# mLSTM layer, then gated linear attention layer, with residuals and norms

A Trainium2 kernel in Tile, and a series of changes to it. Each change is traced through the code, then its result is given.

The kernel builds a list of jobs, and `run_jobs` emits them in order: weight chunks are loaded ahead, split into high and low F32R halves on the Scalar and Vector engines, and multiplied on the Tensor engine with three matmuls per product. Loads go into three raw tiles counted by `n["live"]`, or into "home" tiles of tag t5 gated by `HLA`; `steps` and `later` slot element-wise work between the products. `manual_schedule` keeps the Tensor, Scalar and Vector engines in code order, while the framework supplies semaphores and gives each tile its slot at its first write. The output projection of the second layer uses seven block products P1 to P7, whose sums grow in the PSUM tiles bank["a"], bank["c"] and bank["d"]. `row_done` normalises each block of 128 rows, adds the residual read back from x1_d and stores it.

## The inputs

The reference program's inputs, by name, type and shape:

~~~text
x: float32 [1, 512, 1024]
pre_norm_w: float32 [2, 1024]
post_norm_w: float32 [2, 1024]
m_w_in: float32 [1, 1024, 4096]
m_conv_w: float32 [1, 4, 2048]
m_conv_b: float32 [1, 2048]
m_wq: float32 [1, 4, 512, 512]
m_wk: float32 [1, 4, 512, 512]
m_wv: float32 [1, 4, 512, 512]
m_w_gate: float32 [1, 6144, 8]
m_b_gate: float32 [1, 8]
m_norm_w: float32 [1, 2048]
m_skip: float32 [1, 2048]
m_w_out: float32 [1, 2048, 1024]
g_w_in: float32 [1, 1024, 6160]
g_w_gate_up: float32 [1, 16, 1024]
g_b_gate: float32 [1, 1024]
g_norm_w: float32 [1, 2048]
g_w_out: float32 [1, 2048, 1024]
~~~

## The kernel

This version passes the check below. Parts that the changes do not touch are left out, as marked.

~~~python
from contextlib import ExitStack
import numpy as np
import concourse.bass as bass
import concourse.tile as tile
from concourse import mybir
from concourse._compat import with_exitstack
F32 = mybir.dt.float32
F32R = mybir.dt.float32r
I32 = mybir.dt.int32
AF = mybir.ActivationFunctionType
ALU = mybir.AluOpType
AX = mybir.AxisListType
P = 128
T = 512
D = 1024
E = 2048
KD = D // P
KE = E // P
NH = 4
HT = 4
EPS = 1e-6
NEG = -1.0e30
OFF = [0, 512, 896, 1152]
WID = [512, 384, 256, 128]
SW = 1280
PV_PRE = 0
PV_POST = 16
PV_CW = 32
PV_CB = 96
PV_MNW = 112
PV_SKIP = 128
PV_GB = 144
PV_GNW = 152
PV_BI = 168
PV_BF = 169
NPV = 170
MAX_HALF = 32.0
NT2 = 59
LA = 3
FLA = 2
HLA = 3
NRAW = 3
def exact_scores(nc, A, G, qraw, kraw, sq, masks, tmps, pss, mm, lvl_masks):
    for i in range(2):
        nc.sync.dma_start(masks[i], lvl_masks[i])
    e, sc = tmps
    for h in range(NH):
        nc.vector.memset(A[h], 0.0)
        for lv, half in enumerate([256, 128, 64, 32, 16, 8, 4, 2, 1, 0]):
            for i in range(2):
                g, q, k = (z[2 * h + i] for z in (G, qraw, kraw))
                if half == 0:
                    nc.vector.tensor_copy(sq[i], q)
                    nc.vector.tensor_copy(sq[2 + i], k)
                    continue
                gb = g.rearrange("p (b t) -> p b t", t=2 * half)
                nc.vector.tensor_sub(e.rearrange("p (b t) -> p b t", t=2 * half), gb,
                                     gb[:, :, half - 1:half].broadcast_to(list(gb.shape)))
                nc.scalar.activation(e, e, AF.Abs)
                nc.scalar.activation(e, e, AF.Exp, scale=-1.0 / 16)
                nc.vector.tensor_mul(sq[i], q, e)
                nc.vector.tensor_mul(sq[2 + i], k, e)
            if half >= P:
                for sb in range(4):
                    s0 = sb * P
                    if s0 % (2 * half) >= half:
                        continue
                    t0 = s0 - s0 % (2 * half) + half
                    ps = pss[sb % 2]
                    for i in range(2):
                        mm(ps[:, 0:half], sq[2 + i][:, s0:s0 + P], sq[i][:, t0:t0 + half], i == 0, i == 1)
                    a0 = OFF[sb] + t0 - s0
                    nc.scalar.mul(A[h][:, a0:a0 + half], ps[:, 0:half], 1.0 / 16)
                continue
            m = masks[(lv - 2) // 4][:, (lv - 2) % 4 * P:((lv - 2) % 4 + 1) * P]
            for sb in range(4):
                ps = pss[sb % 2]
                sl = slice(sb * P, (sb + 1) * P)
                for i in range(2):
                    mm(ps[:, 0:P], sq[2 + i][:, sl], sq[i][:, sl], i == 0, i == 1)
                nc.scalar.mul(sc[:, sl], ps[:, 0:P], 1.0 / 16)
                nc.vector.copy_predicated(A[h][:, OFF[sb]:OFF[sb] + P], m, sc[:, sl])
@with_exitstack
def tile_mlstm_gla(ctx, tc, xT, pvec, cst, wg, wgv, w_min, w_qk, w_v, w_mout,
                   w_gqk, w_gr, w_gu, w_gv, w_gz, w_gout, pw, lvl_masks, out):
    nc = tc.nc
    cp = ctx.enter_context(tc.tile_pool(name="cp", bufs=1))
    wp = ctx.enter_context(tc.tile_pool(name="wp", bufs=3))
    tp = ctx.enter_context(tc.tile_pool(name="tp", bufs=1))
    dp = ctx.enter_context(tc.tile_pool(name="dp", bufs=1, space=bass.MemoryType.DRAM))
    pp = ctx.enter_context(tc.tile_pool(name="pp", bufs=1, space=bass.MemoryType.PSUM))
    ctx.enter_context(tc.manual_schedule(engines={mybir.EngineType.PE, mybir.EngineType.Activation,
                                                  mybir.EngineType.DVE}))
    def t2(name, dt=F32):
        return tp.tile([P, T], dt, tag="t2", bufs=NT2, name=name)
    def t2s(name, n, dt=F32):
        return [t2(f"{name}{i}", dt) for i in range(n)]
    def t5(name, dt=F32):
        return tp.tile([P, SW], dt, tag="t5", bufs=7, name=name)
    def psum(name):
        return pp.tile([P, T], F32, tag="ps", bufs=8, name=name)
    def mm(out, lhsT, rhs, start, stop, more=False):
        nc.tensor.matmul(out, lhsT=lhsT, rhs=rhs, start=start, stop=stop, skip_group_check=more)
    HALF = [slice(0, T // 2), slice(T // 2, T)]
    FULL = slice(0, T)
    table = [None]
    def use(name):
        if table[0] != name:
            nc.scalar.preload_act_table_set(name)
            table[0] = name
    LNEXP, SILU = "natural_log_exp_and_others", "silu_and_others"
    def split(hi, lo, src):
        nc.scalar.copy(hi, src)
        nc.vector.tensor_sub(lo, src, hi.bitcast(F32))
    jobs, laters, steps, spare = [], [], [], []
    def job(fn, *srcs, n=1, b=0, la=LA):
        jobs.append((fn, srcs, n, b, la))
    def later(k, fn):
        laters.append([k, fn])
    def load_raw(src):
        raw = wp.tile([P, 1024], F32, tag="raw", name="raw")
        nc.sync.dma_start(raw, src)
        return raw
    def split_chunk(raw, kind):
        if kind == "ring":
            hi = wp.tile([P, 1024], F32R, tag="whi", bufs=4, name="whi")
            lo = wp.tile([P, 1024], F32R, tag="wlo", bufs=4, name="wlo")
        elif kind == "keep":
            hi, lo = t5("khi", F32R)[:, 0:1024], t5("klo", F32R)[:, 0:1024]
        else:
            hi, lo = t2s("khi", 2, F32R), t2s("klo", 2, F32R)
            for i in range(2):
                split(hi[i], lo[i], raw[:, i * T:(i + 1) * T])
            return hi, lo
        split(hi, lo, raw)
        return [hi[:, 0:T], hi[:, T:]], [lo[:, 0:T], lo[:, T:]]
    def part(w, off, n):
        return w[off // T][:, off % T:off % T + n]
    def run_jobs():
        srcs = [x for j in jobs for x in j[1]]
        loads = [(i, x) for i, s in enumerate(srcs) for x in s["loads"]]
        got = [[] for _ in srcs]
        formed, ready = [], []
        n = dict(load=0, live=0)
        def load_some():
            while n["load"] < len(loads):
                i, (ap, home) = loads[n["load"]]
                if home is None and n["live"] == NRAW or home and i > len(ready) + HLA:
                    break
                if home is None:
                    got[i].append(load_raw(ap))
                    n["live"] += 1
                else:
                    got[i].append(home())
                    nc.sync.dma_start(got[i][-1], ap)
                n["load"] += 1
        def form_some():
            while len(formed) < min(len(ready) + 1 + FLA, len(srcs)):
                load_some()
                i = len(formed)
                s = srcs[i]
                if len(got[i]) < len(s["loads"]):
                    break
                formed.append(s["form"](*got[i]) if s["form"] else got[i][0])
                n["live"] -= s["free"][0]
        used = 0
        for fn, ss, steps_n, b, la in jobs:
            used += len(ss)
            while len(ready) < min(used + la, len(srcs)):
                form_some()
                i = len(ready)
                ready.append(split_chunk(formed[i], srcs[i]["kind"]))
                if srcs[i]["after"]:
                    srcs[i]["after"]()
                n["live"] -= srcs[i]["free"][1]
            due = [x for x in laters if x[0] <= 1]
            for x in laters:
                x[0] -= 1
            for x in due:
                laters.remove(x)
                x[1]()
            for _ in range(steps_n):
                if steps:
                    steps.pop(0)()
            for _ in range(b):
                if spare:
                    spare.pop(0)()
            fn(*ready[used - len(ss):used])
        assert not steps and not laters and not spare
        jobs.clear()
    def source(loads, kind="ring", form=None, after=None, free=(0, 1)):
        return dict(loads=loads, kind=kind, form=form, after=after, free=free)
    ring = lambda ap: source([(ap, None)])
    use(SILU)
    xt = t2s("x", KD)
    pv = cp.tile([P, NPV], F32, name="pv")
    nc.scalar.dma_start(pv, pvec)
    def col(i, rows=P):
        return pv[0:rows, i:i + 1]
    raw0 = [wp.tile([P, 1024], F32, tag="raw", name="raw") for _ in range(2)]
    cs = cp.tile([P, 4 * P + 20], F32, name="cs")
    def load_half(i, j):
        sl = slice(j * T, (j + 1) * T)
        nc.sync.dma_start(raw0[i][:, sl], w_min[i][:, sl])
    for k in range(KD):
        nc.sync.dma_start(xt[k], xT[k * P:(k + 1) * P])
        if k < 2:
            load_half(k, 0)
        elif k == 3:
            load_half(0, 1)
            load_half(1, 1)
    nc.sync.dma_start(cs, cst)
    ident = cs[:, 0:P]
    ones_f = cs[:, P:2 * P]
    selg = cs[:, 3 * P:4 * P]
    csr = cp.tile([P, 3 * P + 20], F32R, name="csr")
# ... lines 217 to 220 left out
    epst = cp.tile([P, 1], F32, name="epst")
    nc.vector.memset(epst, EPS)
    tiny = cp.tile([P, 1], F32, name="tiny")
# ... lines 224 to 229 left out
    def rstd_of(accs, n, sl=FULL):
# ... lines 231 to 236 left out
        nc.scalar.activation(rs[:, sl], rs[:, sl], AF.Exp, scale=-0.5)
        return rs
    def add_square(acc, src, sl=FULL, eng=nc.vector):
        sq = t2("sq")
        nc.scalar.square(sq[:, sl], src)
        if acc is None:
            return sq
        eng.tensor_add(acc[:, sl], acc[:, sl], sq[:, sl])
        return acc
    def proj(ps, chunk, rhi, rlo, start=True, stop=True, sl=FULL):
        whi, wlo = chunk
        n = len(rhi)
        for k in range(n):
# ... lines 250 to 252 left out
            mm(ps, wl, rhi[k][:, sl], False, stop and k == n - 1)
    def natural(pss, chunk, base, lhi, llo, total):
        whi, wlo = chunk
        for kk in range(2):
            k = base + kk
# ... lines 258 to 266 left out
    def first_mm(i, k):
        (whi, wlo), ps = first[i], fps[i]
        wh, wl = part(whi, k * P, P), part(wlo, k * P, P)
        mm(ps, wh, ghi[k], k == 0, False)
        mm(ps, wh, glo[k], False, False)
        mm(ps, wl, ghi[k], False, k == KD - 1)
    def split_half(raw, hl, i):
        sl = slice(i * T, (i + 1) * T)
        split(hl[0][:, sl], hl[1][:, sl], raw[:, sl])
    wfirst = [[wp.tile([P, 1024], F32R, tag=t, bufs=4, name=t) for t in ("whi", "wlo")] for _ in range(2)]
# ... lines 277 to 296 left out
    uc_d = dp.tile([KE, P, T], F32, name="uc_d")
    gacc = psum("gacc")
    gcount = [0]
    def gate_add(w, hi, lo):
        for r in (hi, lo):
            mm(gacc[0:16, :], w, r, gcount[0] == 0, False)
            gcount[0] += 1
    vg = cp.tile([P, NH, 4, 8], F32, name="vg")
    vmean = cp.tile([P, 4 * NH], F32, name="vmean")
    def v_gate_load(h, g):
        if g < 2 and h == 0:
            st["wv5", g] = t5("wv")
        st["wv", h, g] = st["wv5", g // 2 % 2][:, g % 2 * T:(g % 2 + 1) * T]
        nc.sync.dma_start(st["wv", h, g], wgv[h, g:g + 1, :].broadcast_to([P, T]))
# ... lines 311 to 319 left out
    def v_gates(h):
        for g in (0, 1, 2, 3):
            v_gate_load(h, g)
        spare.extend([lambda g=g, i=i: v_gate(h, g, i) for g in range(8) for i in range(4)])
    def v_gates_end():
        for h in range(1, NH):
            nc.vector.tensor_add(vg[:, 0], vg[:, 0], vg[:, h])
        for i in range(4):
            mm(gacc[0:8, i * P:(i + 1) * P], vg[:, 0, i, :], ident, False, i == 3)
    A = [None] * NH
    V = [None] * NH
    st = {}
    uh, ul, ch, cl, q, kq = ({} for _ in range(6))
    def u_split(n, src):
        uh[n], ul[n] = t2("uhi", F32R), t2("ulo", F32R)
        split(uh[n], ul[n], src)
# ... lines 336 to 364 left out
    def u_job(n):
        def run(chunk):
            ps = psum("u")
            if n < 4:
                proj(ps, chunk, ghi, glo)
                fps.append(ps)
            else:
                proj(ps, chunk, hhi, hlo)
                u_split(n, ps)
                u_conv(n, ps)
            if n == 2:
                acc = None
                for k in range(KD):
                    acc = add_square(acc, xt[k])
                st["accx"] = acc
                nc.scalar.copy(wgr[:, :, 0:8], wgs)
                nc.vector.tensor_sub(wgr[:, :, 8:16], wgs, wgr[:, :, 0:8].bitcast(F32))
            if n == 3:
                st["rsx"] = rstd_of([st["accx"]], D)
                u_scaled(range(4), fps)
                steps.extend([lambda k=k: h_step((k, k + 1)) for k in range(0, KD, 2)])
# ... lines 386 to 393 left out
    def v_job(h, c):
        def run(chunk):
            if c == 0:
                st["v"] = [psum("v") for _ in range(4)]
            pss = st["v"]
            natural(pss, chunk, 2 * c, [uh[4 * h + i] for i in range(4)], [ul[4 * h + i] for i in range(4)], 4)
            if c == 1:
                later(1, lambda: v_evac(h, pss))
        job(run, ring(w_v[2 * h + c]), n=1, b=4)
    def qk_job(h, which, c):
        d = (q, kq)[which]
        def run(chunk):
            whi, wlo = chunk
            for e in range(2):
                n = 4 * h + 2 * c + e
                ps = psum("qk")
                for k in range(4):
                    wh, wl = part(whi, k * 256 + e * P, P), part(wlo, k * 256 + e * P, P)
                    mm(ps, wh, ch[4 * h + k], k == 0, False)
                    mm(ps, wh, cl[4 * h + k], False, False)
                    mm(ps, wl, ch[4 * h + k], False, k == 3)
                d[n] = t2("qkh", F32R), t2("qkl", F32R)
                split(*d[n], ps)
            def gates():
                for e in range(2):
                    n = 4 * h + 2 * c + e
                    gate_add(wgr[:, 16 * which + n, :], *d[n])
            later(2 if h else 3, gates)
# ... lines 422 to 438 left out
    def z_job(n=1, b=0, early=False):
        i = znext[0]
        znext[0] += 1
        def run(chunk):
            ps = psum("z")
            proj(ps, chunk, *((ghi, glo) if early else (hhi, hlo)))
            def evac():
                zs[i] = t2(f"z{i}")
                if early:
                    nc.vector.tensor_mul(zs[i], ps, st["rsx"])
                else:
                    nc.scalar.copy(zs[i], ps)
                raw_z.append(i)
            later(1, evac)
        job(run, ring(w_min[16 + i]), n=n, b=b)
    def silu_z():
        use(SILU)
        for i in raw_z:
            nc.scalar.activation(zs[i], zs[i], AF.Silu)
        raw_z.clear()
# ... lines 459 to 473 left out
    br = tp.tile([P, T], F32R, tag="br", name="br")
    ac = cp.tile([P, 4 * R16], F32, name="ac")
    g = {}
    def rows(name):
        g[name] = t2(name)[0:R16, :]
        return g[name]
    def gates1():
        v_gates_end()
        nc.vector.memset(br.bitcast(F32), 0.0)
        nc.vector.memset(rows("zr"), 0.0)
        nc.scalar.copy(rows("gs"), gacc[0:16, :])
# ... lines 485 to 516 left out
    S, VS, EM = {}, {}, {}
    def split_scores(h):
        S[h] = t5("shi", F32R), t5("slo", F32R)
        split(*S[h], A[h])
    W = {}
    def decay(h):
        use(LNEXP)
        W[h] = t5("w")
        for sb in range(4):
            ps = psum("dm")
            j = 4 * h + sb
            n = WID[sb]
            mm(ps[:, 0:n], sel_r[0:112, j:j + 1].broadcast_to([112, P]), br[0:112, sb * P:T], True, False)
            mm(ps[:, 0:P], ident_r, mneg_r, False, True)
            nc.scalar.activation(W[h][:, OFF[sb]:OFF[sb] + n], ps[:, 0:n], AF.Exp,
                                 bias=ac[:, sb * R16 + j:sb * R16 + j + 1])
        mps = psum("mps")
        mm(mps, sel_r[0:112, 16 + h:17 + h].broadcast_to([112, P]), br[0:112, :], True, True)
        EM[h] = t2("em")
        nc.scalar.activation(EM[h], mps, AF.Exp, scale=-1.0)
    def weigh(h):
        nc.vector.tensor_mul(A[h], A[h], W[h])
# ... lines 539 to 555 left out
    def m_num(h):
# ... lines 557 to 569 left out
        for vt in range(4):
            attend(NUM[h][vt], h, vt)
            sqs.append(t2("sq"))
            nc.scalar.square(sqs[vt], NUM[h][vt])
            if vt:
# ... lines 575 to 578 left out
    def m_scale(h):
        HC[h] = t2s("hc", 4)
        for vt in range(4):
            n = 4 * h + vt
            nc.vector.scalar_tensor_tensor(HC[h][vt], NUM[h][vt], col(PV_MNW + n), zs[n], op0=ALU.mult, op1=ALU.mult)
    def load_uc(n):
        st["uc", n] = t2("ucr")
        nc.sync.dma_start(st["uc", n], uc_d[n])
    def m_skip(h):
        for vt in range(4):
# ... lines 589 to 601 left out
    def g_rstd(h):
        st["rs", h] = rstd_of([ACC[h]], T)
    def m_y(h, vts):
        for vt in vts:
            nc.vector.tensor_mul(HC[h][vt], HC[h][vt], st["rs", h])
        for vt in vts:
            nc.vector.tensor_add(HC[h][vt], HC[h][vt], zs[4 * h + vt])
    def y_split(h, vts):
        for vt in vts:
            n = 4 * h + vt
            yhi[n], ylo[n] = t2(f"yhi{n}", F32R), t2(f"ylo{n}", F32R)
            split(yhi[n], ylo[n], HC[h][vt])
# ... lines 614 to 628 left out
    def head_steps(h):
# ... lines 630 to 633 left out
        if h + 1 == NH:
            m_y(h, (2, 3))
            y_split(h, range(4))
        else:
            steps.extend([lambda: (split_v(h + 1), m_y(h, (2, 3)), silu_z(), load_uc(4 * h + 4), load_uc(4 * h + 5)),
                          lambda: None,
                          lambda: y_split(h, range(4))])
            if h + 2 < NH:
                steps.append(lambda: (weigh(h + 2), split_scores(h + 2)))
    OUT = {}
    NF = 3
    KP = KD // 2
    def pair(t):
        return t.rearrange("p (a t) -> p a t", a=2)
    def out_full(n, mid=None):
        def run(chunk):
            for half in range(2):
                OUT["ps", n, half] = psum("op")[:, HALF[half]]
                proj(OUT["ps", n, half], chunk, yhi[0:8], ylo[0:8], True, False, HALF[half])
                if mid and half == 0:
                    mid()
        job(run, ring(w_mout[2 * n]))
    def out_job(n, c, half, after=None):
        sl = HALF[half]
        def run(chunk):
            r = slice(8 * c, 8 * c + 8)
            if c == 0:
                OUT["ps", n, half] = psum("op")[:, sl]
            ps = OUT["ps", n, half]
            assert c == 0 or all(yhi[r])
            proj(ps, chunk, yhi[r], ylo[r], c == 0, c == 1, sl)
            if c == 1:
                if n % 2 == 0:
                    OUT["o", half, n // 2] = t2("o")
                OUT["acc", half] = add_square(OUT["acc", half] if n else None, ps, sl)
                nc.scalar.mul(pair(OUT["o", half, n // 2])[:, n % 2, :], ps, col(PV_POST + n))
            if after:
                after()
        job(run, ring(w_mout[2 * n + c]))
    def residual(half):
        sl = HALF[half]
        xr = {}
        def load(k):
            if k < KP:
                xr[k] = t2("xr")
                nc.sync.dma_start(pair(xr[k]), x_rows(k, half))
        def rstd():
            rs = rstd_of([OUT["acc", half]], D, sl)
            OUT["rs", half] = rs[:, sl].unsqueeze(1).broadcast_to([P, 2, T // 2])
            load(0)
            load(1)
        def add(k):
            o = lambda i: OUT["o", half, i]
            if k < KP:
                nc.vector.tensor_mul(pair(o(k)), pair(o(k)), OUT["rs", half])
            if k > 1:
                x1_done(k - 2, pair(o(k - 2)), half)
            if 1 <= k <= KP:
                nc.vector.tensor_add(o(k - 1), o(k - 1), xr[k - 1])
                load(k + 1)
        return rstd, add
    def out_stage(early, after_half, done=0, ahead=0):
        for n in range(done, NF):
            out_full(n, early if n == done else None)
        for n in range(NF, NF + ahead):
            out_job(n, 0, 0)
        for half in range(2):
            for n in range(KD):
                if n >= NF + ahead * (half == 0):
                    out_job(n, 0, half)
                out_job(n, 1, half, after_half if (n, half) == (0, 1) else None)
    for h in range(NH):
        job(lambda h=h: (m_num(h), m_scale(h), m_skip(h)), n=0)
# ... lines 707 to 714 left out
    x1_d = dp.tile([4, P, D], F32, name="x1_d")
    ghi2, glo2 = [None] * KD, [None] * KD
    def x_rows(k, half):
        return xT[2 * k * P:2 * (k + 1) * P, HALF[half]].rearrange("(a p) t -> p a t", p=P)
    acc2 = {}
    def x1_done(kp, x1, half):
        sl = HALF[half]
        for i in range(2):
            k = 2 * kp + i
            if ghi2[k] is None:
                ghi2[k], glo2[k] = t2(f"g2h{k}", F32R), t2(f"g2l{k}", F32R)
            nc.scalar.activation(ghi2[k][:, sl], x1[:, i, :], AF.Identity, scale=col(PV_PRE + 8 + k))
        for i in range(2):
            k = 2 * kp + i
            nc.vector.scalar_tensor_tensor(glo2[k][:, sl], x1[:, i, :], col(PV_PRE + 8 + k),
                                           ghi2[k][:, sl].bitcast(F32), op0=ALU.mult, op1=ALU.subtract)
        x1 = x1.rearrange("p a t -> p (a t)")
        acc2[half] = add_square(acc2.get(half), x1, FULL, nc.gpsimd)
        x1 = pair(x1)
        def turn():
            ps, xn = psum("xt"), t2("xn")
            for j in range(2):
                for i in range(2):
                    nc.tensor.transpose(ps[:, (2 * j + i) * P:(2 * j + i + 1) * P],
                                        x1[:, i, j * P:(j + 1) * P], ident)
            nc.scalar.copy(xn, ps)
            nc.sync.dma_start(x1_d[2 * half:2 * half + 2, :, kp * 256:(kp + 1) * 256].rearrange("j p c -> p j c"),
                              xn.rearrange("p (j c) -> p j c", j=2))
        later(8 if half == 0 else 4, turn)
    def after_half0():
        rstd, add = residual(0)
        steps.append(rstd)
        for k in range(KP + 2):
            steps.extend([lambda k=k: add(k), lambda: None])
    rstdB, addB = residual(1)
    out_stage(lambda: (head_steps(NH - 1), steps.extend([lambda: None] * 4 + [lambda i=i: gla_weights(i // 2, i % 2) for i in range(4)])),
              after_half0, 2, 2)
    wrst, guw = [None] * 2, [None] * 2
    def gla_weights(i, part):
        if i + part == 0:
            wgrr = st["wgrr"] = t2("wgrr")[:, 0:128].rearrange("p (a b) -> p a b", b=16)
            nc.sync.dma_start(wgrr, w_gr)
            st["wg5"] = t5("wrst", F32R), t5("guw", F32R)
        wr, gw = st["wg5"]
        if part:
            gur = st["gur"]
            guw[i] = gw[:, T * i:T * (i + 1)]
            nc.scalar.copy(guw[i][0:96], gur[0:96])
            nc.vector.tensor_sub(guw[i][64:96], gur[64:96], guw[i][64:96].bitcast(F32))
            return
        wrst[i] = wr[:, 384 * i:384 * (i + 1)].rearrange("p (k a b c) -> p k a b c", k=4, a=3, b=2)
        gur = st["gur"] = t2("gur")
        for g6 in range(6):
            nc.sync.dma_start(gur[16 * g6:16 * (g6 + 1), :], w_gu[:, i * T:(i + 1) * T])
        for g3 in range(3):
            ws, wd = st["wgrr"][:, 4 * i:4 * i + 4, :], wrst[i]
            nc.scalar.copy(wd[:, :, g3, 0, :], ws)
            nc.vector.tensor_sub(wd[:, :, g3, 1, :], ws, wd[:, :, g3, 0, :].bitcast(F32))
    rst = tp.tile([96, T], F32R, tag="br", name="rst")
    rs1 = cp.tile([P, T], F32, name="rs1")
    rcol = cp.tile([P, 4], F32, name="rcol")
# ... lines 776 to 797 left out
    def rstd_columns():
        ps = psum("rc")
        for i in range(4):
            nc.tensor.transpose(ps[:, i * P:(i + 1) * P], rs1[:, i * P:(i + 1) * P], ident)
        nc.vector.tensor_copy(rcol, ps.rearrange("p (a b) -> p a b", b=P)[:, :, 0])
    G = [None] * 8
    nref = cp.tile([P, 8], F32, name="nref")
    psc, nsc, pbi, nbi = (cp.tile([P, 8], F32, name=f"gx{i}") for i in range(4))
# ... lines 806 to 826 left out
    sqk = [None] * 2
    def gqk(which, j, chunk, sl=FULL):
        raw = (qraw, kraw)[which]
        if raw[j] is None:
            raw[j] = t2("qkraw")
        ps = psum("gqk")[:, sl]
        proj(ps, chunk, ghi2, glo2, True, True, sl)
        return lambda: nc.vector.tensor_mul(raw[j][:, sl], ps, rs1[:, sl])
    def gscale(which, j):
        e = t2("e")
        use(LNEXP)
        if which == 0:
            nc.scalar.activation(e, G[j], AF.Exp, scale=psc[:, j:j + 1], bias=pbi[:, j:j + 1])
        else:
            nc.scalar.activation(e, G[j], AF.Exp, scale=nsc[:, j:j + 1], bias=nbi[:, j:j + 1])
        if j < 4 and sqk[j // 2] is None:
            sqk[j // 2] = t2s(f"sqk{j // 2}", 4)
        nc.vector.tensor_mul(sqk[j // 2 % 2][2 * which + j % 2], (qraw, kraw)[which][j], e)
    def gscore(h):
        sq = sqk[h % 2]
        A[h] = t5(f"GA{h}")
        for sb in range(4):
            ps = psum("gsc")
# ... lines 850 to 856 left out
    kept = {}
    def kept_a(w, j, kind, la=LA):
        def run(chunk):
            kept[w, j] = chunk
            later(1, gqk(w, j, chunk, HALF[0]))
        job(run, source([(w_gqk[w, j], None)], kind), n=2, la=la)
    def kept_b(w, j):
        job(lambda: later(2, gqk(w, j, kept[w, j], HALF[1])))
    head = [(0, 0), (1, 0), (0, 1), (1, 1), (0, 2)]
    job(lambda: pre_rstd(0), n=0)
# ... lines 867 to 872 left out
    kept_a(*head[4], "keep2", 0)
    job(lambda: low_rank_evac(0), n=8, la=0)
    job(lambda: low_rank(1), la=0)
    kept_b(*head[0])
    job(lambda: pre_rstd(1))
# ... lines 878 to 884 left out
    job(rstd_columns)
    def full_qk(w, j, after):
        def run(chunk):
            ev = gqk(w, j, chunk)
            later(1, lambda: (ev(), after and after()))
        job(run, ring(w_gqk[w, j]))
    rest = [(w, j) for h in range(NH) for w, j in ((0, 2 * h), (1, 2 * h), (0, 2 * h + 1), (1, 2 * h + 1))
            if (w, j) not in head]
    todo = [lambda: gate_up(2), lambda: (gscale(0, 0), gscale(1, 0)), lambda: gate_up(3),
            lambda: (gscale(0, 1), gscale(1, 1))]
    for j in range(2, 8):
        if j + 2 < 8:
            todo.append(lambda j=j: gate_up(j + 2))
        if j % 2 == 0:
            todo.append(lambda j=j: gscore(j // 2 - 1))
        if j < 7:
            todo.append(lambda j=j: (gscale(0, j), gscale(1, j)))
    for i, (w, j) in enumerate(rest):
        a, b = len(todo) * i // len(rest), len(todo) * (i + 1) // len(rest)
        full_qk(w, j, lambda fs=todo[a:b]: [f() for f in fs])
    def gv_job(h, c):
        def run(chunk):
            if c == 0:
                st["gv", h] = [psum("gv") for _ in range(4)]
            pss = st["gv", h]
            natural(pss, chunk, 2 * c, ghi2, glo2, 8)
            if c == 3:
                def evac():
                    VS[h] = t2s("gvhi", 4, F32R), t2s("gvlo", 4, F32R)
                    for i in range(4):
                        hi, lo = VS[h][0][i], VS[h][1][i]
                        nc.scalar.activation(hi, pss[i], AF.Identity, scale=rcol[:, i:i + 1])
                        nc.vector.scalar_tensor_tensor(lo, pss[i], rcol[:, i:i + 1], hi.bitcast(F32),
                                                       op0=ALU.mult, op1=ALU.subtract)
                later(1, evac)
        job(run, ring(w_gv[h, c]))
    mx = cp.tile([P, 1], F32, name="mx")
    mx1 = cp.tile([1, 1], F32, name="mx1")
    wide = cp.tile([1, 1], I32, name="wide")
    def range_test():
        mxp = psum("mxp")
        nc.tensor.transpose(mxp[0:1, 0:P], mx, ident)
        nc.vector.reduce_max(mx1, mxp[0:1, 0:P], axis=AX.X)
        nc.vector.tensor_scalar(wide, mx1, scalar1=MAX_HALF, scalar2=None, op0=ALU.is_gt)
# ... lines 929 to 947 left out
    def g_y(h, vt):
# ... lines 949 to 951 left out
        if h < 2:
            Y[0, n] = y
            nc.gpsimd.tensor_sub(y[:, HALF[1]], y[:, HALF[1]], y[:, HALF[0]])
        else:
            Y[1, n - 8] = y
    def gz_job(n):
        def run(chunk):
            ps = psum("gz")
            proj(ps, chunk, ghi2, glo2)
            zs[n] = t2(f"gz{n}")
            nc.vector.tensor_mul(zs[n], ps, rs1)
            def act():
                use(SILU)
                nc.scalar.activation(zs[n], zs[n], AF.Silu)
            later(1, act)
        job(run, ring(w_gz[n]))
    job(lambda: nc.vector.reduce_max(mx, nref, axis=AX.X), n=0)
    gz_job(0)
# ... lines 970 to 978 left out
    for h in range(NH):
# ... lines 980 to 986 left out
        if h + 1 < NH:
            gz_job(4 * h + 4)
            job(lambda h=h: (g_rstd(h), split_scores(h + 1)), n=0)
            for i in range(1, 4):
                gz_job(4 * h + 4 + i)
                job(lambda h=h, i=i: (g_y(h, i - 1), g_y(h, 3) if i == 3 else None))
                if h == 2:
                    job(lambda i=i: [operand("1", k, Y[0, k]) for k in range((0, 2, 5)[i - 1], (2, 5, 8)[i - 1])], n=0)
    OPS, Y = {}, {}
    def operand(name, k, src):
        OPS[name, k] = t2("yhi", F32R), t2("ylo", F32R)
        split(*OPS[name, k], src)
    def combine(k, eng):
        y1, y2 = Y[0, k], Y[1, k]
        a, b = HALF
        eng.tensor_sub(y1[:, b], y2[:, b], y1[:, b])
        eng.tensor_sub(y1[:, a], y1[:, b], y1[:, a])
        eng.tensor_sub(y2[:, a], y2[:, a], y1[:, b])
    def operand4(c):
        OPS["4", c] = t2("yhi", F32R), t2("ylo", F32R)
        for i in range(2):
            split(*(z[:, HALF[i]] for z in OPS["4", c]), Y[1, 2 * c + i][:, HALF[0]])
    def block(name, k):
        what, half = {"P1": ("1", 0), "P5": ("1", 1), "P2": ("2", 0), "P3": ("2", 1),
                      "P7": ("3", 0), "P6": ("3", 1), "P4": ("4", k % 2)}[name]
        return [z[:, HALF[half]] for z in OPS[what, k // 2 if what == "4" else k]]
    bank, sums, parts = {}, {}, {}
    def product(name, to, chunks, tb, c0=0):
        if (to, tb) not in bank:
            bank[to, tb] = psum("op")
        ps = bank[to, tb]
        for c, (whi, wlo) in enumerate(chunks):
            for i in range(2):
                k = 2 * (c0 + c) + i
                yh, yl = (z[:, tb * P:(tb + 1) * P] for z in block(name, k))
                more = name in ("P6", "P7", "P4", "P3")
                mm(ps, yh, whi[i], k == 0 and not more, False, more)
                mm(ps, yh, wlo[i], False, False, more)
                mm(ps, yl, whi[i], False, k == 7, more)
    sm, raw11, raw12, raw22, last = ([None] * 4 for _ in range(5))
    sub = nc.gpsimd.tensor_sub
    def p1(c):
        def f(a11):
            raw11[c] = a11
            return a11
        return source([(w_gout[0, 0, c], lambda: t5("a11")[:, 0:1024])], form=f, free=(0, 0))
    def p5(c):
        def f(a21, a22):
            nc.gpsimd.tensor_add(a21, a21, a22)
            sm[c] = a21
            return a21
        def to_s2():
            sub(sm[c], sm[c], raw11[c])
        return source([(w_gout[1, 0, c], lambda: t5("sm")[:, 0:1024]), (w_gout[1, 1, c], None)], form=f,
                      after=to_s2, free=(1, 0))
    def p2(c):
        def f(a12):
            raw12[c] = a12
            return a12
        def to_s4():
            sub(raw12[c], raw12[c], sm[c])
        return source([(w_gout[0, 1, c], None)], form=f, after=to_s4, free=(0, 0))
    def p7(c):
        def f(a22):
            sub(sm[c], a22, sm[c])
            raw22[c] = a22
            return sm[c]
        def to_p4():
            last[c] = split_chunk(raw22[c], "t2")
        return source([(w_gout[1, 1, c], None)], form=f, after=to_p4)
    SRC = {"P1": p1, "P5": p5, "P2": p2, "P7": p7, "P3": lambda c: source([], form=lambda: raw12[c]),
           "P6": lambda c: source([], form=lambda: sm[c], free=(0, 0))}
    TO = {"P1": "a", "P6": "a", "P7": "a", "P4": "a", "P5": "c", "P3": "c", "P2": "d"}
    def prod_job(name, c, n=1, la=LA):
        def run(chunk):
            for tb in range(2):
                product(name, TO[name], [chunk], tb, c)
            if c == 3:
                if name in ("P1", "P5", "P6", "P7"):
                    AFTER[name]()
                else:
                    later(8 if name == "P2" else 2, AFTER[name])
        job(run, SRC[name](c), n=n, la=la)
    def keep_copy(name, to):
        for tb in range(2):
            sums[name, tb] = t2(name)
            nc.scalar.copy(sums[name, tb], bank[to, tb])
    ssq = cp.tile([P, 8], F32, name="ssq")
    rso = cp.tile([P, 4], F32, name="rso")
    res = {}
    def load_res(r):
        for m in range(2):
            res[r, m] = t2("xr")
            nc.sync.dma_start(res[r, m], x1_d[r, :, m * T:(m + 1) * T])
    def part_sum(r, m, src):
        junk = t2("sq")
        nc.scalar.activation(junk, src, AF.Square, accum_out=ssq[:, 2 * r + m:2 * r + m + 1])
    def part_scale(r, m, src, eng):
        if (r, m) not in parts:
            parts[r, m] = t2("o")
        eng.tensor_mul(parts[r, m], src, st["pw"][:, m * T:(m + 1) * T])
    def out_part(r, m, to, name, tb):
        parts[r, m] = t2("o")
        nc.vector.tensor_add(parts[r, m], bank[to, tb], sums[name, tb])
        part_sum(r, m, parts[r, m])
        part_scale(r, m, parts[r, m], nc.gpsimd)
    def row_done(r):
        c = rso[:, r:r + 1]
        use(LNEXP)
        nc.vector.tensor_add(c, ssq[:, 2 * r:2 * r + 1], ssq[:, 2 * r + 1:2 * r + 2])
        nc.scalar.activation(c, c, AF.Ln, bias=epst, scale=1.0 / D)
        nc.scalar.activation(c, c, AF.Exp, scale=-0.5)
        for m in (0, 1):
            o = parts[r, m]
            nc.vector.scalar_tensor_tensor(o, o, c, res[r, m], op0=ALU.mult, op1=ALU.add)
            nc.sync.dma_start(out[r * P:(r + 1) * P, m * T:(m + 1) * T], o)
    def after_p6():
        keep_copy("u2", "a")
    def after_p7():
        for tb in range(2):
            out_part(2 + tb, 1, "a", "e5", tb)
        row_done(2)
        row_done(3)
    def after_p3():
        for tb in range(2):
            out_part(2 + tb, 0, "c", "u2", tb)
    AFTER = {"P1": lambda: keep_copy("e1", "a"), "P5": lambda: keep_copy("e5", "c"), "P6": after_p6,
             "P2": lambda: [out_part(tb, 0, "d", "e1", tb) for tb in range(2)], "P7": after_p7, "P3": after_p3}
    def tail_y(v):
        g_y(NH - 1, v)
        g_y(NH - 1, v + 1)
        for k in (4 + v, 5 + v):
            operand("2", k, Y[1, k])
    for c in range(4):
        prod_job("P1", c)
        prod_job("P5", c)
        if c == 1:
            job(lambda: (g_rstd(NH - 1), steps.extend(
                [lambda: tail_y(0), lambda: tail_y(2), lambda: None, lambda: None]
                + [lambda k=k: (combine(k, nc.vector), combine(k + 1, nc.vector)) for k in (4, 6)]
                + [lambda k=k: (operand("3", k, Y[0, k]), operand("3", k + 1, Y[0, k + 1])) for k in range(0, 8, 2)]
                + [lambda c=c: operand4(c) for c in range(4)])), n=0)
    def load_pw():
        st["pw"] = t5("pw")[:, 0:D]
        nc.sync.dma_start(st["pw"], pw.broadcast_to([P, D]))
    job(load_pw, n=0)
    for name, c in (("P2", 0), ("P2", 1), ("P3", 0), ("P2", 2), ("P3", 1), ("P2", 3), ("P3", 2),
                    ("P6", 0), ("P6", 1), ("P6", 2), ("P6", 3), ("P3", 3), ("P7", 0), ("P7", 1), ("P7", 2)):
        prod_job(name, c)
    job(lambda: [load_res(r) for r in (2, 3)], n=0)
    prod_job("P7", 3)
    job(lambda: [load_res(r) for r in (0, 1)], n=0)
    def last_row(r):
        part_sum(r, 1, bank["a", r])
        part_scale(r, 1, bank["a", r], nc.vector)
        row_done(r)
    job(lambda: product("P4", "a", last, 0), n=2)
    job(lambda: (product("P4", "a", last, 1), last_row(0), last_row(1)), n=13)
    run_jobs()
def _host(inputs):
    a = {k: np.ascontiguousarray(np.asarray(v)) for k, v in inputs.items()}
    cc = np.ascontiguousarray
    out = {}
    out["xT"] = cc(a["x"].reshape(T, D).T)
    pm = lambda v: v.reshape(-1, P).T
    c1 = lambda v: np.concatenate([np.repeat(v, 4), np.zeros(P - 16, np.float32)])[:, None]
    bg = a["m_b_gate"].reshape(8)
    out["pvec"] = cc(np.concatenate([
        pm(a["pre_norm_w"]), pm(a["post_norm_w"]), pm(a["m_conv_w"]), pm(a["m_conv_b"]),
        pm(a["m_norm_w"]), pm(a["m_skip"]), pm(a["g_b_gate"]), pm(a["g_norm_w"]),
        c1(bg[:4]), c1(bg[4:])], axis=1))
    cst = np.zeros((P, 4 * P + 20), np.float32)
    cst[:, 0:P] = np.eye(P)
    cst[:, P:2 * P] = 1.0
    s, t = np.meshgrid(np.arange(P), np.arange(P), indexing="ij")
    cst[:, 2 * P:3 * P] = np.where(t < s, NEG, 0.0)
    for h in range(4):
        for sb in range(4):
            j = 4 * h + sb
            for base in (0, 8):
                cst[base + h, 3 * P + j] = 1.0
                cst[base + 4 + h, 3 * P + 16 + j] = 1.0
            cst[j, 3 * P + 32:3 * P + 36] = (np.arange(4) >= sb)
            cst[j, 4 * P + j] = 1.0
            cst[32 + j, 4 * P + j] = 1.0
        cst[64 + 4 * h, 4 * P + 16 + h] = 1.0
        cst[96 + 4 * h, 4 * P + 16 + h] = 1.0
    out["cst"] = cst
    mg = a["m_w_gate"].reshape(48, P, 8)
    out["wg"] = cc(mg[:32].transpose(1, 0, 2))
    out["wgv"] = cc(a["m_w_gate"].reshape(3, 4, 512, 8)[2].transpose(0, 2, 1))
    wv = a["m_wv"].reshape(4, 512, 512)
    colc = lambda w, kt, n: cc(w.reshape(kt, P, w.shape[1] // n, n).transpose(2, 1, 0, 3).reshape(-1, P, kt * n))
    rowc = lambda w: cc(w.reshape(w.shape[0] // 256, 2, P, w.shape[1]).transpose(0, 2, 1, 3).reshape(-1, P, 1024))
    out["w_min"] = colc(a["m_w_in"].reshape(D, 2 * E), 8, P)
    out["w_qk"] = np.stack([np.concatenate([colc(a[n].reshape(4, 512, 512)[h], 4, 256) for h in range(4)])
                            for n in ("m_wq", "m_wk")])
    out["w_v"] = np.concatenate([rowc(wv[h]) for h in range(4)])
    outc = lambda w: cc(w.reshape(2, 8, P, 8, P).transpose(3, 0, 2, 1, 4).reshape(16, P, 1024))
    out["w_mout"] = outc(a["m_w_out"].reshape(E, D))
    gw = a["g_w_in"].reshape(D, 6160)
    out["w_gqk"] = np.stack([colc(gw[:, 0:1024], 8, P), colc(gw[:, 1024:2048], 8, P)])
    out["w_gr"] = cc(gw[:, 6144:].reshape(8, P, 16).transpose(1, 0, 2))
    out["w_gu"] = cc(a["g_w_gate_up"].reshape(16, 1024))
    out["w_gv"] = np.stack([rowc(cc(gw[:, 2048 + 512 * h:2048 + 512 * (h + 1)])) for h in range(4)])
    out["w_gz"] = colc(gw[:, 4096:6144], 8, P)
    out["w_gout"] = cc(a["g_w_out"].reshape(2, 4, 2, P, 2, T).transpose(4, 0, 1, 3, 2, 5).reshape(2, 2, 4, P, 1024))
    out["pw"] = cc(a["post_norm_w"][1:2])
    lm = np.zeros((8, P, P), np.int32)
    for i, half in enumerate([64, 32, 16, 8, 4, 2, 1]):
        lm[i] = (s // (2 * half) == t // (2 * half)) & (s % (2 * half) < half) & (t % (2 * half) >= half)
    lm[7] = s == t
    out["lvl_masks"] = lm.reshape(2, 4, P, P).transpose(0, 2, 1, 3).reshape(2, P, 4 * P)
    return {k: cc(v) for k, v in out.items()}
_INS = ["xT", "pvec", "cst", "wg", "wgv", "w_min", "w_qk", "w_v", "w_mout",
        "w_gqk", "w_gr", "w_gu", "w_gv", "w_gz", "w_gout", "pw", "lvl_masks"]
def kernel(**inputs):
    import concourse.bacc as bacc
# ... lines 1205 to 1208 left out
    for name in _INS:
        arr = host[name]
        arrays[f"in_{name}"] = arr
        args.append(nc.dram_tensor(f"in_{name}", arr.shape, mybir.dt.from_np(arr.dtype), kind="ExternalInput").ap())
    args.append(nc.dram_tensor("out_dram", (T, D), F32, kind="ExternalOutput").ap())
    with tile.TileContext(nc) as tc:
        tile_mlstm_gla(tc, *args)
    r = run_bass_kernel_spmd(nc, [arrays], core_ids=[0])
    return np.ascontiguousarray(r.results[0]["out_dram"]).reshape(1, T, D)
~~~

## The check

Each version is built for the chip and then run in the instruction-level simulator with its race detector on. The run must end, and the outputs must be finite and agree with the reference within bounds. A version can fail by a data race (a PSUM bank conflict among them), a semaphore race, a deadlock, NaN or inf, wrong values, a read of memory that it has not written, or a refusal by the build. The simulator fills memory that was never written with NaN and refuses most reads of bytes that still belong to an earlier tile. Tile gives a tile its slot at its first write; tiles of one tag take their slots in the order in which the code first writes them, while other ready work may be reordered; a deadlock over slots is found when the kernel is built.

## Change 1, to the kernel above

~~~diff
--- before.py
+++ after.py
@@ -38,7 +38,7 @@
 NT2 = 59
 LA = 3
 FLA = 2
-HLA = 3
+HLA = 6
 NRAW = 3
 def exact_scores(nc, A, G, qraw, kraw, sq, masks, tmps, pss, mm, lvl_masks):
     for i in range(2):
@@ -740,7 +740,7 @@
             nc.scalar.copy(xn, ps)
             nc.sync.dma_start(x1_d[2 * half:2 * half + 2, :, kp * 256:(kp + 1) * 256].rearrange("j p c -> p j c"),
                               xn.rearrange("p (j c) -> p j c", j=2))
-        later(8 if half == 0 else 4, turn)
+        later(2, turn)
     def after_half0():
         rstd, add = residual(0)
         steps.append(rstd)
@@ -1023,7 +1023,7 @@
                 mm(ps, yh, whi[i], k == 0 and not more, False, more)
                 mm(ps, yh, wlo[i], False, False, more)
                 mm(ps, yl, whi[i], False, k == 7, more)
-    sm, raw11, raw12, raw22, last = ([None] * 4 for _ in range(5))
+    sm, raw11, raw12 = ([None] * 4 for _ in range(3))
     sub = nc.gpsimd.tensor_sub
     def p1(c):
         def f(a11):
@@ -1048,25 +1048,20 @@
         return source([(w_gout[0, 1, c], None)], form=f, after=to_s4, free=(0, 0))
     def p7(c):
         def f(a22):
-            sub(sm[c], a22, sm[c])
-            raw22[c] = a22
-            return sm[c]
-        def to_p4():
-            last[c] = split_chunk(raw22[c], "t2")
-        return source([(w_gout[1, 1, c], None)], form=f, after=to_p4)
+            sub(a22, a22, sm[c])
+            return a22
+        return source([(w_gout[1, 1, c], None)], form=f)
     SRC = {"P1": p1, "P5": p5, "P2": p2, "P7": p7, "P3": lambda c: source([], form=lambda: raw12[c]),
-           "P6": lambda c: source([], form=lambda: sm[c], free=(0, 0))}
+           "P6": lambda c: source([], form=lambda: sm[c], free=(0, 0)),
+           "P4": lambda c: source([(w_gout[1, 1, c], None)], "t2")}
     TO = {"P1": "a", "P6": "a", "P7": "a", "P4": "a", "P5": "c", "P3": "c", "P2": "d"}
-    def prod_job(name, c, n=1, la=LA):
+    def prod_job(name, c, n=1):
         def run(chunk):
             for tb in range(2):
                 product(name, TO[name], [chunk], tb, c)
             if c == 3:
-                if name in ("P1", "P5", "P6", "P7"):
-                    AFTER[name]()
-                else:
-                    later(8 if name == "P2" else 2, AFTER[name])
-        job(run, SRC[name](c), n=n, la=la)
+                later(1, AFTER[name])
+        job(run, SRC[name](c), n=n)
     def keep_copy(name, to):
         for tb in range(2):
             sums[name, tb] = t2(name)
@@ -1102,14 +1097,16 @@
             nc.sync.dma_start(out[r * P:(r + 1) * P, m * T:(m + 1) * T], o)
     def after_p6():
         keep_copy("u2", "a")
+        st["pw"] = t5("pw")[:, 0:D]
+        nc.sync.dma_start(st["pw"], pw.broadcast_to([P, D]))
     def after_p7():
         for tb in range(2):
             out_part(2 + tb, 1, "a", "e5", tb)
-        row_done(2)
-        row_done(3)
     def after_p3():
         for tb in range(2):
             out_part(2 + tb, 0, "c", "u2", tb)
+        row_done(2)
+        row_done(3)
     AFTER = {"P1": lambda: keep_copy("e1", "a"), "P5": lambda: keep_copy("e5", "c"), "P6": after_p6,
              "P2": lambda: [out_part(tb, 0, "d", "e1", tb) for tb in range(2)], "P7": after_p7, "P3": after_p3}
     def tail_y(v):
@@ -1120,28 +1117,26 @@
     for c in range(4):
         prod_job("P1", c)
         prod_job("P5", c)
-        if c == 1:
+        if c == 0:
             job(lambda: (g_rstd(NH - 1), steps.extend(
-                [lambda: tail_y(0), lambda: tail_y(2), lambda: None, lambda: None]
+                [lambda: tail_y(0), lambda: tail_y(2)]
                 + [lambda k=k: (combine(k, nc.vector), combine(k + 1, nc.vector)) for k in (4, 6)]
                 + [lambda k=k: (operand("3", k, Y[0, k]), operand("3", k + 1, Y[0, k + 1])) for k in range(0, 8, 2)]
                 + [lambda c=c: operand4(c) for c in range(4)])), n=0)
-    def load_pw():
-        st["pw"] = t5("pw")[:, 0:D]
-        nc.sync.dma_start(st["pw"], pw.broadcast_to([P, D]))
-    job(load_pw, n=0)
-    for name, c in (("P2", 0), ("P2", 1), ("P3", 0), ("P2", 2), ("P3", 1), ("P2", 3), ("P3", 2),
-                    ("P6", 0), ("P6", 1), ("P6", 2), ("P6", 3), ("P3", 3), ("P7", 0), ("P7", 1), ("P7", 2)):
+    for name, c in (("P2", 0), ("P3", 0), ("P2", 1), ("P3", 1), ("P2", 2), ("P3", 2), ("P6", 0), ("P6", 1), ("P6", 2),
+                    ("P6", 3), ("P2", 3), ("P7", 0), ("P7", 1), ("P7", 2), ("P7", 3)):
         prod_job(name, c)
     job(lambda: [load_res(r) for r in (2, 3)], n=0)
-    prod_job("P7", 3)
+    prod_job("P3", 3)
     job(lambda: [load_res(r) for r in (0, 1)], n=0)
+    hold = []
     def last_row(r):
         part_sum(r, 1, bank["a", r])
         part_scale(r, 1, bank["a", r], nc.vector)
         row_done(r)
-    job(lambda: product("P4", "a", last, 0), n=2)
-    job(lambda: (product("P4", "a", last, 1), last_row(0), last_row(1)), n=13)
+    for c in range(4):
+        job(lambda chunk, c=c: (hold.append(chunk), product("P4", "a", [chunk], 0, c)), SRC["P4"](c), n=2)
+    job(lambda: (product("P4", "a", hold, 1), last_row(0), last_row(1)), n=13)
     run_jobs()
 def _host(inputs):
     a = {k: np.ascontiguousarray(np.asarray(v)) for k, v in inputs.items()}
~~~

The change raises HLA to 6, runs each turn two jobs after x1_done, reloads a22 for P4, and reorders the final products with their evacuations and steps. Two things are to be checked: whether the a11 and sm tiles loaded ahead leave t5 slots for split_scores(3) to finish, and whether each copy out of bank["a"] and bank["c"] precedes the next product accumulated there.

`load_some` issues a home load while `i` is at most `len(ready) + HLA`. Let r be the source index of gz_job(15). With la = 3 it is split in gz_job(12)'s job, when len(ready) = r. The printed sources that follow, P1 and P5 for c = 0, 1, 2, are r+1 to r+6. The splits of gz_job(13) and gz_job(14) have freed raw places for the a22 of c = 0 and 1, so the list runs on: HLA = 6 admits three a11 and three sm. The next job is split_scores(3). Its source A[3] holds a seventh t5 slot, and bufs=7, so shi finds none.

The first a11 comes free only after its ring split and to_s2, and every sm later. Those ring splits begin with `nc.scalar.copy(hi, src)`, emitted from gz_job(13) on, and manual_schedule keeps Activation in code order behind shi's copy. A[3] is freed only by that same split. All seven holders wait for shi, and shi waits for them.

The copies out of the banks do precede the next product, since `later(1, AFTER[name])` fires before the following job's fn. The schedule stops before them.

Verdict: it deadlocks.

Result: the version deadlocked.

~~~text
DeadlockException: Deadlock detected!
Tile raw_8703 (needed by I-8704, InstDMACopy from kernel.py::122) is waiting for a slot of tag 'raw' (without tag= or offset=, a tile's tag is its name) of pool 'wp' (bufs=3); all of that tag's slots are held by raw_8433, raw_8482, raw_8649.
Tile shi_8381 (needed by I-8383, InstTensorCopy from kernel.py::113) is waiting for a slot of tag 't5' of pool 'tp' (bufs=7); all of that tag's slots are held by GA3_6190, a11_8183, a11_8217, a11_8338, sm_8185, sm_8219, sm_8340.
If the tiles on a line above must be live at the same time, raise bufs= for their tag or give some of them another tag.
  line 1209, in kernel: with tile.TileContext(nc) as tc:
~~~

## Change 2, to the kernel above

~~~diff
--- before.py
+++ after.py
@@ -740,7 +740,7 @@
             nc.scalar.copy(xn, ps)
             nc.sync.dma_start(x1_d[2 * half:2 * half + 2, :, kp * 256:(kp + 1) * 256].rearrange("j p c -> p j c"),
                               xn.rearrange("p (j c) -> p j c", j=2))
-        later(8 if half == 0 else 4, turn)
+        later(2, turn)
     def after_half0():
         rstd, add = residual(0)
         steps.append(rstd)
@@ -1048,25 +1048,20 @@
         return source([(w_gout[0, 1, c], None)], form=f, after=to_s4, free=(0, 0))
     def p7(c):
         def f(a22):
-            sub(sm[c], a22, sm[c])
-            raw22[c] = a22
-            return sm[c]
-        def to_p4():
-            last[c] = split_chunk(raw22[c], "t2")
-        return source([(w_gout[1, 1, c], None)], form=f, after=to_p4)
+            sub(a22, a22, sm[c])
+            return a22
+        return source([(w_gout[1, 1, c], None)], form=f)
     SRC = {"P1": p1, "P5": p5, "P2": p2, "P7": p7, "P3": lambda c: source([], form=lambda: raw12[c]),
-           "P6": lambda c: source([], form=lambda: sm[c], free=(0, 0))}
+           "P6": lambda c: source([], form=lambda: sm[c], free=(0, 0)),
+           "P4": lambda c: source([(w_gout[1, 1, c], None)], "t2")}
     TO = {"P1": "a", "P6": "a", "P7": "a", "P4": "a", "P5": "c", "P3": "c", "P2": "d"}
-    def prod_job(name, c, n=1, la=LA):
+    def prod_job(name, c, n=1):
         def run(chunk):
             for tb in range(2):
                 product(name, TO[name], [chunk], tb, c)
             if c == 3:
-                if name in ("P1", "P5", "P6", "P7"):
-                    AFTER[name]()
-                else:
-                    later(8 if name == "P2" else 2, AFTER[name])
-        job(run, SRC[name](c), n=n, la=la)
+                later(1, AFTER[name])
+        job(run, SRC[name](c), n=n)
     def keep_copy(name, to):
         for tb in range(2):
             sums[name, tb] = t2(name)
@@ -1102,14 +1097,16 @@
             nc.sync.dma_start(out[r * P:(r + 1) * P, m * T:(m + 1) * T], o)
     def after_p6():
         keep_copy("u2", "a")
+        st["pw"] = t5("pw")[:, 0:D]
+        nc.sync.dma_start(st["pw"], pw.broadcast_to([P, D]))
     def after_p7():
         for tb in range(2):
             out_part(2 + tb, 1, "a", "e5", tb)
-        row_done(2)
-        row_done(3)
     def after_p3():
         for tb in range(2):
             out_part(2 + tb, 0, "c", "u2", tb)
+        row_done(2)
+        row_done(3)
     AFTER = {"P1": lambda: keep_copy("e1", "a"), "P5": lambda: keep_copy("e5", "c"), "P6": after_p6,
              "P2": lambda: [out_part(tb, 0, "d", "e1", tb) for tb in range(2)], "P7": after_p7, "P3": after_p3}
     def tail_y(v):
@@ -1120,28 +1117,26 @@
     for c in range(4):
         prod_job("P1", c)
         prod_job("P5", c)
-        if c == 1:
+        if c == 0:
             job(lambda: (g_rstd(NH - 1), steps.extend(
-                [lambda: tail_y(0), lambda: tail_y(2), lambda: None, lambda: None]
+                [lambda: tail_y(0), lambda: tail_y(2)]
                 + [lambda k=k: (combine(k, nc.vector), combine(k + 1, nc.vector)) for k in (4, 6)]
                 + [lambda k=k: (operand("3", k, Y[0, k]), operand("3", k + 1, Y[0, k + 1])) for k in range(0, 8, 2)]
                 + [lambda c=c: operand4(c) for c in range(4)])), n=0)
-    def load_pw():
-        st["pw"] = t5("pw")[:, 0:D]
-        nc.sync.dma_start(st["pw"], pw.broadcast_to([P, D]))
-    job(load_pw, n=0)
-    for name, c in (("P2", 0), ("P2", 1), ("P3", 0), ("P2", 2), ("P3", 1), ("P2", 3), ("P3", 2),
-                    ("P6", 0), ("P6", 1), ("P6", 2), ("P6", 3), ("P3", 3), ("P7", 0), ("P7", 1), ("P7", 2)):
+    for name, c in (("P2", 0), ("P3", 0), ("P2", 1), ("P3", 1), ("P2", 2), ("P3", 2), ("P6", 0), ("P6", 1), ("P6", 2),
+                    ("P6", 3), ("P2", 3), ("P7", 0), ("P7", 1), ("P7", 2), ("P7", 3)):
         prod_job(name, c)
     job(lambda: [load_res(r) for r in (2, 3)], n=0)
-    prod_job("P7", 3)
+    prod_job("P3", 3)
     job(lambda: [load_res(r) for r in (0, 1)], n=0)
+    hold = []
     def last_row(r):
         part_sum(r, 1, bank["a", r])
         part_scale(r, 1, bank["a", r], nc.vector)
         row_done(r)
-    job(lambda: product("P4", "a", last, 0), n=2)
-    job(lambda: (product("P4", "a", last, 1), last_row(0), last_row(1)), n=13)
+    for c in range(4):
+        job(lambda chunk, c=c: (hold.append(chunk), product("P4", "a", [chunk], 0, c)), SRC["P4"](c), n=2)
+    job(lambda: (product("P4", "a", hold, 1), last_row(0), last_row(1)), n=13)
     run_jobs()
 def _host(inputs):
     a = {k: np.ascontiguousarray(np.asarray(v)) for k, v in inputs.items()}
~~~

The change runs each turn two jobs after x1_done, forms P7 in a22, reloads a22 for P4, and reorders the final products, evacuations and steps. Two things are to be checked: whether each AFTER call reads its bank between the intended products with st["pw"] and res already set, and whether the raw and t2 tiles held for P3 and P4 always find slots.

`later(1, AFTER[name])` fires in the next job, after its splits and before its fn. The e1 copy runs in P5 3's job, ahead of P6 on bank["a"]; the e5 copy runs in P2 0's job, ahead of P3 0 on bank["c"]. after_p6 runs in P2 3's job, between P6 3 and P7 0, and sets st["pw"] before P2's out_part in P7 0's job. after_p7 falls in the first load_res job, before P4. after_p3 follows P3 3, when res for rows 2 and 3 is loaded. The Trainium skill's PSUM page allows a synchronised read of a partial sum inside a group.

P2 frees nothing and P3 frees one, so each a12 stays counted until P3's split. P2 3's a12 is held across four P7 sources, leaving two of three raw places to turn over. Each P3 or P7 job c reads k = 2c and 2c+1, so at P7 2's job t2 still holds OPS "2" 4, "3" 8, "4" 8, u2 2, e5 2 and two parts: 26 of 59. P4 0 and P4 1 bring at most 34. The other two chunks are split after P7 3's matmuls, by which all "3" tiles are released. The steps keep their order and move earlier, and turn reads an o tile that nothing writes after x1_done.

Verdict: it passes the check.

Result: the version passed the check.

## Change 3, on top of change 2

~~~diff
--- before.py
+++ after.py
@@ -38,7 +38,7 @@
 NT2 = 59
 LA = 3
 FLA = 2
-HLA = 3
+HLA = 6
 NRAW = 3
 def exact_scores(nc, A, G, qraw, kraw, sq, masks, tmps, pss, mm, lvl_masks):
     for i in range(2):
@@ -740,7 +740,7 @@
             nc.scalar.copy(xn, ps)
             nc.sync.dma_start(x1_d[2 * half:2 * half + 2, :, kp * 256:(kp + 1) * 256].rearrange("j p c -> p j c"),
                               xn.rearrange("p (j c) -> p j c", j=2))
-        later(2, turn)
+        later(8 if half == 0 else 4, turn)
     def after_half0():
         rstd, add = residual(0)
         steps.append(rstd)
@@ -1023,13 +1023,13 @@
                 mm(ps, yh, whi[i], k == 0 and not more, False, more)
                 mm(ps, yh, wlo[i], False, False, more)
                 mm(ps, yl, whi[i], False, k == 7, more)
-    sm, raw11, raw12, raw22, last = ([None] * 4 for _ in range(5))
+    sm, raw11, raw12 = ([None] * 4 for _ in range(3))
     sub = nc.gpsimd.tensor_sub
     def p1(c):
         def f(a11):
             raw11[c] = a11
             return a11
-        return source([(w_gout[0, 0, c], lambda: t5("a11")[:, 0:1024])], form=f, free=(0, 0))
+        return source([(w_gout[0, 0, c], None)], form=f, free=(0, 0))
     def p5(c):
         def f(a21, a22):
             nc.gpsimd.tensor_add(a21, a21, a22)
@@ -1038,7 +1038,7 @@
         def to_s2():
             sub(sm[c], sm[c], raw11[c])
         return source([(w_gout[1, 0, c], lambda: t5("sm")[:, 0:1024]), (w_gout[1, 1, c], None)], form=f,
-                      after=to_s2, free=(1, 0))
+                      after=to_s2, free=(1, 1))
     def p2(c):
         def f(a12):
             raw12[c] = a12
@@ -1115,8 +1115,8 @@
         for k in (4 + v, 5 + v):
             operand("2", k, Y[1, k])
     for c in range(4):
-        prod_job("P1", c)
-        prod_job("P5", c)
+        prod_job("P1", c, n=2)
+        prod_job("P5", c, n=2)
         if c == 0:
             job(lambda: (g_rstd(NH - 1), steps.extend(
                 [lambda: tail_y(0), lambda: tail_y(2)]
~~~

The change raises HLA to 6, loads a11 into raw tiles released after to_s2, restores the longer turn delays, and runs two steps per P1 and P5 job. Two things are to be checked: whether n["live"] counts every raw tile held through raw11 until its last reader, and whether the sm tiles loaded further ahead leave t5 slots for split_scores(3).

P1's source now takes its a11 from load_raw, for which load_some adds one to `n["live"]`, and free=(0, 0) subtracts nothing. P5 adds one for a22. Its free=(1, 1) subtracts one once f has emitted the add that reads a22, and one after `srcs[i]["after"]()`, where to_s2 has emitted `sub(sm[c], sm[c], raw11[c])`, a11's last reader. Two go in and two come out for each c. When P5 must be split, only its own a11 is still counted from earlier sources, so a22 finds one of three places.

Loads go in list order and `break` at the first that must wait. When gz_job(15) is split, in gz_job(12)'s job, its raw tile plus a11 and a22 of c = 0 make three. The a11 of c = 1 stops the list, and no further load_some call comes before split_scores(3). One sm has been written. With A[3], and even with both tiles of S[2] still in use, four of seven t5 slots are taken; shi and slo fit, and the other sm tiles are written after them.

Verdict: it passes the check.

Result: the version passed the check.

## Change 4, on top of change 3

~~~diff
--- before.py
+++ after.py
@@ -740,7 +740,7 @@
             nc.scalar.copy(xn, ps)
             nc.sync.dma_start(x1_d[2 * half:2 * half + 2, :, kp * 256:(kp + 1) * 256].rearrange("j p c -> p j c"),
                               xn.rearrange("p (j c) -> p j c", j=2))
-        later(8 if half == 0 else 4, turn)
+        later(2, turn)
     def after_half0():
         rstd, add = residual(0)
         steps.append(rstd)
@@ -1115,11 +1115,11 @@
         for k in (4 + v, 5 + v):
             operand("2", k, Y[1, k])
     for c in range(4):
-        prod_job("P1", c, n=2)
-        prod_job("P5", c, n=2)
-        if c == 0:
+        prod_job("P1", c)
+        prod_job("P5", c)
+        if c == 1:
             job(lambda: (g_rstd(NH - 1), steps.extend(
-                [lambda: tail_y(0), lambda: tail_y(2)]
+                [lambda: tail_y(0), lambda: tail_y(2), lambda: None, lambda: None]
                 + [lambda k=k: (combine(k, nc.vector), combine(k + 1, nc.vector)) for k in (4, 6)]
                 + [lambda k=k: (operand("3", k, Y[0, k]), operand("3", k + 1, Y[0, k + 1])) for k in range(0, 8, 2)]
                 + [lambda c=c: operand4(c) for c in range(4)])), n=0)
~~~

The change runs each turn two jobs after x1_done, returns P1 and P5 to one step per job, and starts the tail steps later with two empty ones. Two things are to be checked: whether every OPS entry is written before product reads it for P2, P3, P6, P7 and P4, and whether turn reads a finished x1 and fills x1_d before load_res.

`run_jobs` pops steps before it calls `fn`, one per product job here. The extending job stands after P5 1, so tail_y(0) and tail_y(2) run in the jobs of P1 2 and P5 2 and write OPS "2" for k = 4 to 7; P2 0 comes after both. The two empty steps fall on P1 3 and P5 3, and the two combine steps on P2 0 and P3 0. The four operand "3" steps run with P2 1, P3 1, P2 2 and P3 2, the last one directly before P6 0, the first reader; P7 is later. The four operand4 steps run with P6 0 to P6 3, before any P4 product.

In `add`, o(j) is multiplied in add(j), receives xr in add(j+1) and goes to x1_done in add(j+2). Nothing writes it afterwards, so turn two jobs later reads the finished value. Two halves of four turns, each two blocks of 128 rows by 256 columns, fill x1_d. x1_done also writes the ghi2 halves that every full_qk and gz_job reads, so all turns are emitted long before load_res. x1_d is a pool tile, so the framework makes each read wait for its writes.

Verdict: it passes the check.

Result: the version passed the check.

## Change 5, on top of change 3

~~~diff
--- before.py
+++ after.py
@@ -740,7 +740,7 @@
             nc.scalar.copy(xn, ps)
             nc.sync.dma_start(x1_d[2 * half:2 * half + 2, :, kp * 256:(kp + 1) * 256].rearrange("j p c -> p j c"),
                               xn.rearrange("p (j c) -> p j c", j=2))
-        later(8 if half == 0 else 4, turn)
+        later(2, turn)
     def after_half0():
         rstd, add = residual(0)
         steps.append(rstd)
@@ -1023,13 +1023,13 @@
                 mm(ps, yh, whi[i], k == 0 and not more, False, more)
                 mm(ps, yh, wlo[i], False, False, more)
                 mm(ps, yl, whi[i], False, k == 7, more)
-    sm, raw11, raw12 = ([None] * 4 for _ in range(3))
+    sm, raw11, raw12, raw22, last = ([None] * 4 for _ in range(5))
     sub = nc.gpsimd.tensor_sub
     def p1(c):
         def f(a11):
             raw11[c] = a11
             return a11
-        return source([(w_gout[0, 0, c], None)], form=f, free=(0, 0))
+        return source([(w_gout[0, 0, c], lambda: t5("a11")[:, 0:1024])], form=f, free=(0, 0))
     def p5(c):
         def f(a21, a22):
             nc.gpsimd.tensor_add(a21, a21, a22)
~~~

The change runs each turn two jobs after x1_done, moves a11 from raw back to t5 tiles, and declares raw22 and last again. Two things are to be checked: whether p5's free=(1, 1) keeps n["live"] equal to the raw tiles in use, and whether the a11 and sm tiles loaded ahead under HLA = 6 leave t5 slots for split_scores(3).

P5's source has one load through load_raw, its a22, and a11 now goes home to t5 without touching `n["live"]`. free=(1, 1) still subtracts two, so the count drops one below the raw tiles in use at each P5. That is a fault, but its first effect follows P5 0's split in gz_job(14)'s job; the t5 wait below is emitted earlier.

gz_job(15), at source index r, is split in gz_job(12)'s job with len(ready) = r. P1 and P5 for c = 0, 1, 2 stand at r+1 to r+6, and `i > len(ready) + HLA` stops none of them with HLA = 6. The a22 of c = 0 and 1 fit in the raw places that gz_job(13) and gz_job(14) gave back. So three a11 and three sm are written before split_scores(3), and A[3], its input, makes seven of bufs=7.

shi needs an eighth. a11 and sm are released only after ring splits whose `nc.scalar.copy(hi, src)` stands behind shi's copy in Activation's fixed order, and A[3] only by split_scores(3) itself. Nothing can move.

Verdict: it deadlocks.

Result: the version deadlocked.

~~~text
DeadlockException: Deadlock detected!
Tile raw_8651 (needed by I-8652, InstDMACopy from kernel.py::122) is waiting for a slot of tag 'raw' (without tag= or offset=, a tile's tag is its name) of pool 'wp' (bufs=3); all of that tag's slots are held by raw_8433, raw_8482, raw_8484.
Tile shi_8381 (needed by I-8383, InstTensorCopy from kernel.py::113) is waiting for a slot of tag 't5' of pool 'tp' (bufs=7); all of that tag's slots are held by GA3_6190, a11_8183, a11_8217, a11_8338, sm_8185, sm_8219, sm_8340.
If the tiles on a line above must be live at the same time, raise bufs= for their tag or give some of them another tag.
  line 1209, in kernel: with tile.TileContext(nc) as tc:
~~~
